# Gemm matmul ordering and bank handling, SSD transposes and decay-matrix computation batched over both chunks, PLE projection evacuated to SBUF

A Trainium2 kernel in Tile, reviewed for correctness before it was run.

## The reference

~~~python
import math
import jax, jax.numpy as jnp
from jax import lax
import numpy as np
D_MODEL = 2048
BATCH = 1
SEQ = 256
DEPTH = 1
PLE_DIM = 256
D_FF = 5632
CONV_WIDTH = D_MODEL
SC_KERNEL = 3
SSD_HEADS = 32
SSD_HEAD_DIM = 64
SSD_WIDTH = SSD_HEADS * SSD_HEAD_DIM
SSD_STATE = 128
SSD_GROUPS = 4
SSD_CONV = 4
CHUNK = 128
SSD_BC = SSD_GROUPS * SSD_STATE
SSD_XBC = SSD_WIDTH + 2 * SSD_BC
MIX_WIDTH = CONV_WIDTH + SSD_WIDTH
IN_COLS = 3 * CONV_WIDTH + SSD_WIDTH + SSD_XBC + SSD_HEADS
EPS = 1e-6
kernel_name = 'hymba_shortconv_ssd_macaron_ple'
def rmsnorm(x, w):
    xf = x.astype(jnp.float32)
    y = xf * lax.rsqrt(jnp.mean(xf * xf, axis=-1, keepdims=True) + EPS)
    return (y * w.astype(jnp.float32)).astype(x.dtype)
def gated_group_rmsnorm(y, z, w):
    g = (y * jax.nn.silu(z.astype(jnp.float32)))
    shp = g.shape
    g = g.reshape(shp[:-1] + (SSD_GROUPS, shp[-1] // SSD_GROUPS))
    g = g * lax.rsqrt(jnp.mean(g * g, axis=-1, keepdims=True) + EPS)
    return g.reshape(shp) * w.astype(jnp.float32)
def causal_dwconv(x, w):
    k = w.shape[0]
    c = x.shape[-1]
    return lax.conv_general_dilated(
        x, w[:, None, :].astype(x.dtype), window_strides=(1,), padding=[(k - 1, 0)],
        dimension_numbers=('NWC', 'WIO', 'NWC'), feature_group_count=c)
def swiglu(x, w_in, w_out):
    g, u = jnp.split(x @ w_in, 2, axis=-1)
    return (jax.nn.silu(g) * u) @ w_out
def segsum_exp(a_cs):
    n = a_cs.shape[-1]
    mask = jnp.tril(jnp.ones((n, n), dtype=bool))
    diff = a_cs[..., :, None] - a_cs[..., None, :]
    return jnp.where(mask, jnp.exp(jnp.where(mask, diff, 0.0)), 0.0)
def ssd_chunked(x, dt, a, bm, cm):
    b, L = x.shape[0], x.shape[1]
    nc = L // CHUNK
    r = SSD_HEADS // SSD_GROUPS
    X = (x * dt[..., None]).reshape(b, nc, CHUNK, SSD_GROUPS, r, SSD_HEAD_DIM)
    A = (dt * a).reshape(b, nc, CHUNK, SSD_GROUPS, r).transpose(0, 1, 3, 4, 2)
    Bc = bm.reshape(b, nc, CHUNK, SSD_GROUPS, SSD_STATE)
    Cc = cm.reshape(b, nc, CHUNK, SSD_GROUPS, SSD_STATE)
    a_cs = jnp.cumsum(A, axis=-1)
    Lmat = segsum_exp(a_cs)
    CB = jnp.einsum('bclgn,bcsgn->bcgls', Cc, Bc)
    y_diag = jnp.einsum('bcgls,bcgrls,bcsgrp->bclgrp', CB, Lmat, X)
    decay_states = jnp.exp(a_cs[..., -1:] - a_cs)
    states = jnp.einsum('bclgn,bcgrl,bclgrp->bcgrpn', Bc, decay_states, X)
    chunk_decay = jnp.exp(a_cs[..., -1])
    def step(s, inp):
        st, dec = inp
        return s * dec[..., None, None] + st, s
    s0 = jnp.zeros((b, SSD_GROUPS, r, SSD_HEAD_DIM, SSD_STATE), jnp.float32)
    _, prev = lax.scan(step, s0, (states.transpose(1, 0, 2, 3, 4, 5), chunk_decay.transpose(1, 0, 2, 3)))
    prev = prev.transpose(1, 0, 2, 3, 4, 5)
    y_off = jnp.einsum('bclgn,bcgrpn,bcgrl->bclgrp', Cc, prev, jnp.exp(a_cs))
    return (y_diag + y_off).reshape(b, L, SSD_HEADS, SSD_HEAD_DIM)
def hybrid_mixer(u, w_in, sc_conv_w, ssd_conv_w, ssd_conv_b, dt_bias, a_log, d_skip, ssd_norm_w, w_out):
    b, L, _ = u.shape
    zall = u @ w_in
    cuts = [CONV_WIDTH, 2 * CONV_WIDTH, 3 * CONV_WIDTH, 3 * CONV_WIDTH + SSD_WIDTH,
            3 * CONV_WIDTH + SSD_WIDTH + SSD_XBC]
    sc_b, sc_c, sc_x, z, xbc, dt_raw = jnp.split(zall, cuts, axis=-1)
    y_a = sc_b * causal_dwconv(sc_c * sc_x, sc_conv_w)
    xbc = jax.nn.silu(causal_dwconv(xbc, ssd_conv_w) + ssd_conv_b.astype(xbc.dtype))
    xs, bm, cm = jnp.split(xbc, [SSD_WIDTH, SSD_WIDTH + SSD_BC], axis=-1)
    f32 = jnp.float32
    dt = jax.nn.softplus(dt_raw.astype(f32) + dt_bias.astype(f32))
    a = -jnp.exp(a_log.astype(f32))
    x4 = xs.astype(f32).reshape(b, L, SSD_HEADS, SSD_HEAD_DIM)
    y = ssd_chunked(x4, dt, a,
                    bm.astype(f32).reshape(b, L, SSD_GROUPS, SSD_STATE),
                    cm.astype(f32).reshape(b, L, SSD_GROUPS, SSD_STATE))
    y = (y + d_skip.astype(f32)[:, None] * x4).reshape(b, L, SSD_WIDTH)
    y_b = gated_group_rmsnorm(y, z, ssd_norm_w).astype(u.dtype)
    return jnp.concatenate([y_a, y_b], axis=-1) @ w_out
def setup_inputs(seed: int = 0) -> dict:
    key = jax.random.key(seed)
    ks = jax.random.split(key, 24)
    f32 = jnp.float32
    def nrm(k, shape, fan_in):
        return jax.random.normal(k, shape, f32) * (fan_in ** -0.5)
    def gain(k, shape):
        return 1.0 + 0.02 * jax.random.normal(k, shape, f32)
    dt0 = jnp.exp(jax.random.uniform(ks[10], (DEPTH, SSD_HEADS), f32, math.log(1e-3), math.log(1e-1)))
    return {
        'x': jax.random.normal(ks[0], (BATCH, SEQ, D_MODEL), f32),
        'p': jax.random.normal(ks[1], (DEPTH, BATCH, SEQ, PLE_DIM), f32),
        'ffn1_norm': gain(ks[2], (DEPTH, D_MODEL)),
        'ffn1_w_in': nrm(ks[3], (DEPTH, D_MODEL, 2 * D_FF), D_MODEL),
        'ffn1_w_out': nrm(ks[4], (DEPTH, D_FF, D_MODEL), D_FF),
        'mix_norm': gain(ks[5], (DEPTH, D_MODEL)),
        'mix_w_in': nrm(ks[6], (DEPTH, D_MODEL, IN_COLS), D_MODEL),
        'sc_conv_w': nrm(ks[7], (DEPTH, SC_KERNEL, CONV_WIDTH), SC_KERNEL),
        'ssd_conv_w': nrm(ks[8], (DEPTH, SSD_CONV, SSD_XBC), SSD_CONV),
        'ssd_conv_b': 0.02 * jax.random.normal(ks[9], (DEPTH, SSD_XBC), f32),
        'ssd_dt_bias': dt0 + jnp.log(-jnp.expm1(-dt0)),
        'ssd_a_log': jnp.log(jax.random.uniform(ks[11], (DEPTH, SSD_HEADS), f32, 1.0, 16.0)),
        'ssd_d': gain(ks[12], (DEPTH, SSD_HEADS)),
        'ssd_norm': gain(ks[13], (DEPTH, SSD_WIDTH)),
        'mix_w_out': nrm(ks[14], (DEPTH, MIX_WIDTH, D_MODEL), MIX_WIDTH),
        'ffn2_norm': gain(ks[15], (DEPTH, D_MODEL)),
        'ffn2_w_in': nrm(ks[16], (DEPTH, D_MODEL, 2 * D_FF), D_MODEL),
        'ffn2_w_out': nrm(ks[17], (DEPTH, D_FF, D_MODEL), D_FF),
        'ple_norm': gain(ks[18], (DEPTH, D_MODEL)),
        'ple_w_gate': nrm(ks[19], (DEPTH, D_MODEL, D_MODEL), D_MODEL),
        'ple_w_proj': nrm(ks[20], (DEPTH, PLE_DIM, D_MODEL), PLE_DIM),
        'final_norm': gain(ks[21], (D_MODEL,)),
    }
def reference(x, p, ffn1_norm, ffn1_w_in, ffn1_w_out, mix_norm, mix_w_in, sc_conv_w, ssd_conv_w,
              ssd_conv_b, ssd_dt_bias, ssd_a_log, ssd_d, ssd_norm, mix_w_out, ffn2_norm, ffn2_w_in,
              ffn2_w_out, ple_norm, ple_w_gate, ple_w_proj, final_norm):
    h = x
    for i in range(DEPTH):
        h = h + 0.5 * swiglu(rmsnorm(h, ffn1_norm[i]), ffn1_w_in[i], ffn1_w_out[i])
        h = h + hybrid_mixer(rmsnorm(h, mix_norm[i]), mix_w_in[i], sc_conv_w[i], ssd_conv_w[i],
                             ssd_conv_b[i], ssd_dt_bias[i], ssd_a_log[i], ssd_d[i], ssd_norm[i],
                             mix_w_out[i])
        h = h + 0.5 * swiglu(rmsnorm(h, ffn2_norm[i]), ffn2_w_in[i], ffn2_w_out[i])
        gate = jax.nn.sigmoid(rmsnorm(h, ple_norm[i]) @ ple_w_gate[i])
        h = h + gate * (p[i] @ ple_w_proj[i])
    return rmsnorm(h, final_norm)
_first_inputs = setup_inputs
def setup_inputs(seed=0):
    import zlib
    import numpy as np
    out = dict(_first_inputs(seed))
    spreads = {}
    factors = {'ffn1_norm': 5.21,
     'ssd_conv_b': 4.121,
     'ssd_d': 200.0,
     'ssd_norm': 122.087,
     'ffn2_norm': 28.257,
     'ple_norm': 200.0,
     'final_norm': 21.022,
     'mix_norm': 3.331,
     'ple_w_gate': 14.617,
     'p': 3.318,
     'ple_w_proj': 3.314}
    for name, (base, spread) in spreads.items():
        noise = np.random.default_rng([zlib.crc32(name.encode()), seed]).standard_normal(out[name].shape)
        drawn = base * np.exp(spread * noise) if base else spread * noise
        out[name] = __import__('jax').numpy.asarray(drawn.astype(out[name].dtype))
    for name, factor in factors.items():
        out[name] = (out[name] * factor).astype(out[name].dtype)
    return out
_narrow_inputs = setup_inputs
def setup_inputs(seed=0):
    out = dict(_narrow_inputs(seed))
    wider = {'ssd_d': 4.15, 'ple_norm': 12.0, 'ple_w_gate': 3.42, 'final_norm': 3.1}
    for name, times in wider.items():
        mean = out[name].mean()
        out[name] = (mean + times * (out[name] - mean)).astype(out[name].dtype)
    return out
_drawn_inputs = setup_inputs
def setup_inputs(seed=0):
    import zlib
    import numpy as np
    out = dict(_drawn_inputs(seed))
    spreads = {}
    factors = {}
    for name, (base, spread) in spreads.items():
        noise = np.random.default_rng([zlib.crc32(name.encode()), seed]).standard_normal(out[name].shape)
        drawn = base * np.exp(spread * noise) if base else spread * noise
        out[name] = __import__('jax').numpy.asarray(drawn.astype(out[name].dtype))
    for name, factor in factors.items():
        out[name] = (out[name] * factor).astype(out[name].dtype)
    return out
~~~

## The kernel before

This version passed the check below.

~~~python
from contextlib import ExitStack
import concourse.bass as bass
import concourse.tile as tile
from concourse import mybir
from concourse.masks import make_identity
from concourse._compat import with_exitstack
F32 = mybir.dt.float32
F32R = mybir.dt.float32r
AF = mybir.ActivationFunctionType
ALU = mybir.AluOpType
PSUM = bass.MemoryType.PSUM
P = 128
T = 256
D = 2048
KD = D // P
DFF = 5632
KF = DFF // P
HEADS = 32
HD = 64
GROUPS = 4
NCH = 2
EPS = 1e-6
KC = 4
NEG = -1.0e30
C_B, C_C, C_X, C_Z, C_XS, C_BM, C_CM, C_DT = 0, 2048, 4096, 6144, 8192, 10240, 10752, 11264
MIX_ORDER = [("bc", i, C_BM + i * P) for i in range(8)]
MIX_ORDER += [("xs", i, C_XS + i * P) for i in range(16)]
SC_ORDER = []
for _j in range(0, 16, 2):
    for _i in (_j, _j + 1):
        SC_ORDER += [("c", _i, C_C + _i * P), ("x", _i, C_X + _i * P)]
    SC_ORDER += [("b", _j, C_B + _j * P), ("b", _j + 1, C_B + (_j + 1) * P)]
Z_ORDER = [("z", i, C_Z + i * P) for i in range(16)]
ALL_ORDER = MIX_ORDER + SC_ORDER + Z_ORDER
S_N1, S_NM, S_N2, S_NP, S_NF, S_SN, S_D = (16 * i for i in range(7))
S_SC = 112
S_CW = S_SC + 48
S_CB = S_CW + 96
S_ALL = S_CB + 24
@with_exitstack
def block_kernel(ctx, tc, xT, pT, small, dtp, w1, o1, wm, wdt, om, w2, o2, wg, wp, out):
    nc = tc.nc
    cst = ctx.enter_context(tc.tile_pool(name="cst", bufs=1))
    blk = ctx.enter_context(tc.tile_pool(name="blk", bufs=6))
    raw = ctx.enter_context(tc.tile_pool(name="raw", bufs=4))
    wsp = ctx.enter_context(tc.tile_pool(name="wsp", bufs=3))
    ev = ctx.enter_context(tc.tile_pool(name="ev", bufs=2))
    tmp = ctx.enter_context(tc.tile_pool(name="tmp", bufs=1))
    acc_p = ctx.enter_context(tc.tile_pool(name="acc_p", bufs=2, space=PSUM))
    aux_p = ctx.enter_context(tc.tile_pool(name="aux_p", bufs=4, space=PSUM))
    V, A, G = nc.vector, nc.scalar, nc.gpsimd
    def aux(name):
        return aux_p.tile([P, 512], F32, tag="aux", name=name)
    warm = cst.tile([P, 1], F32, name="warm")
    V.memset(warm, 0.0)
    A.activation(out=warm, in_=warm, func=AF.Exp)
    h = cst.tile([P, KD, T], F32, name="h")
    sm = cst.tile([P, S_ALL], F32, name="sm")
    nc.scalar.dma_start(out=sm, in_=small)
    dtv = cst.tile([HEADS, 2], F32, name="dtv")
    nc.scalar.dma_start(out=dtv, in_=dtp)
    ident = cst.tile([P, P], F32, name="ident")
    make_identity(nc, ident)
    ones = cst.tile([P, P], F32, name="ones")
    G.memset(ones, 1.0)
    tri = cst.tile([P, P], F32, name="tri")
    G.affine_select(out=tri, in_=ones, pattern=[[1, P]], compare_op=ALU.is_ge, fill=0.0,
                    base=0, channel_multiplier=-1)
    stri = cst.tile([P, P], F32, name="stri")
    G.affine_select(out=stri, in_=ones, pattern=[[-1, P]], compare_op=ALU.is_gt, fill=0.0,
                    base=0, channel_multiplier=1)
    mneg = cst.tile([P, P], F32, name="mneg")
    V.tensor_scalar(out=mneg, in0=stri, scalar1=NEG, scalar2=None, op0=ALU.mult)
    pick = cst.tile([2 * HEADS, HEADS], F32R, name="pick")
    V.tensor_tensor(out=pick, in0=ident[0:2 * HEADS, 0:HEADS], in1=ident[0:2 * HEADS, HEADS:2 * HEADS], op=ALU.add)
    half = cst.tile([P, 2], F32, name="half")
    G.memset(half, -0.5)
    def parts(src, nk, cols):
        w = raw.tile([P, KC, 256], F32, tag="w", name="w")
        nc.sync.dma_start(out=w[:, :nk, :cols], in_=src)
        hi = wsp.tile([P, KC, 256], F32R, tag="hi", name="hi")
        lo = wsp.tile([P, KC, 256], F32R, tag="lo", name="lo")
        with tc.high_priority(44):
            A.copy(out=hi[:, :nk, :cols], in_=w[:, :nk, :cols])
            V.tensor_tensor(out=lo[:, :nk, :cols], in0=w[:, :nk, :cols],
                            in1=hi[:, :nk, :cols].bitcast(F32), op=ALU.subtract)
        return hi, lo
    class Gemm:
        def __init__(self, src, K, rhs, cols=256, one=False, acc=None, twice=True):
            self.src, self.K, self.rhs, self.cols, self.one, self.twice = src, K, rhs, cols, one, twice
            self.acc = acc_p.tile([P, 2, 512], F32, tag="acc", name="acc") if acc is None else acc
        def chunk(self, k0, k1):
            hi, lo = parts(self.src[:, k0:k1, :], k1 - k0, self.cols)
            for j in range(self.cols // P):
                js = slice(j * P, (j + 1) * P)
                order = "HL" * (k1 - k0)
                if k1 - k0 == KC and (k0 % 16 + j == 0 or self.twice and k0 % 16 + j == 9):
                    order = "HHLLHHLL"
                todo, acc, nh, nl = [], self.acc[:, j, :], k0, k0
                for part in order:
                    if part == "H":
                        k, w, nh = nh, hi, nh + 1
                    else:
                        k, w, nl = nl, lo, nl + 1
                    x, a = self.rhs(k), w[:, k - k0, js]
                    if self.one:
                        todo += [(acc[:, 0:T], a, x[:, i:i + T]) for i in ((0, T) if part == "H" else (0,))]
                    elif part == "H":
                        todo.append((acc, a, x))
                    else:
                        todo.append((acc[:, T:], a, x[:, 0:T]))
                for n, (o, a, b) in enumerate(todo):
                    nc.tensor.matmul(o, lhsT=a, rhs=b, start=(k0 == 0 and n == 0),
                                     stop=(k1 == self.K and n == len(todo) - 1))
        def all(self):
            for k0 in range(0, self.K, KC):
                self.chunk(k0, min(k0 + KC, self.K))
            return self.acc
    def gemm(*args, **kw):
        return Gemm(*args, **kw).all()
    def gather(acc, n=2, scale=1.0):
        lo = ev.tile([P, 2, T], F32, tag="elo", name="elo")
        A.mul(out=lo[:, :n, :], in_=acc[:, :n, T:], mul=scale)
        s = ev.tile([P, 2, T], F32, tag="esum", name="esum")
        V.scalar_tensor_tensor(out=s[:, :n, :], in0=acc[:, :n, 0:T], scalar=scale,
                               in1=lo[:, :n, :], op0=ALU.mult, op1=ALU.add)
        return s
    def split(dst, src, w=None):
        if w is None:
            A.copy(out=dst[:, 0:T], in_=src)
            V.tensor_tensor(out=dst[:, T:], in0=src, in1=dst[:, 0:T].bitcast(F32), op=ALU.subtract)
        else:
            A.activation(out=dst[:, 0:T], in_=src, func=AF.Copy, scale=w)
            V.scalar_tensor_tensor(out=dst[:, T:], in0=src, scalar=w,
                                   in1=dst[:, 0:T].bitcast(F32), op0=ALU.mult, op1=ALU.subtract)
    def new_x():
        a = blk.tile([P, 8, 512], F32R, tag="blk", name="xa")
        b = blk.tile([P, 8, 512], F32R, tag="blk", name="xb")
        return lambda k: (a if k < 8 else b)[:, k % 8, :]
    def bc2(r):
        return r.unsqueeze(1).to_broadcast([P, 2, T])
    class Norm:
        def __init__(self, n, tag):
            self.n, self.tag, self.acc, self.more = n, tag, None, None
        def add(self, src, n=2, last=False):
            sq = ev.tile([P, 2, T], F32, tag="sq", name="sq")
            A.activation(out=sq[:, 0:n, :], in_=src, func=AF.Square)
            if last:
                self.more = sq
            elif self.acc is None:
                self.acc = tmp.tile([P, T], F32, tag=self.tag + "a", name="nacc")
                V.tensor_tensor(out=self.acc, in0=sq[:, 0, :], in1=sq[:, 1, :], op=ALU.add)
            else:
                for i in range(n):
                    V.tensor_tensor(out=self.acc, in0=self.acc, in1=sq[:, i, :], op=ALU.add)
        def total(self, src, ps, start, stop):
            for c in range(NCH):
                nc.tensor.matmul(ps[c], lhsT=src[:, c * P:(c + 1) * P], rhs=ones[:, 0:1], start=start, stop=stop)
        def begin(self):
            self.ps = [aux("nps")[:, 0:1] for _ in range(NCH)]
            self.total(self.acc, self.ps, True, False)
        def sums(self):
            v = tmp.tile([P, 2], F32, tag="nv", name="nv", bufs=2)
            if self.more is None:
                ps = aux("nps")
                self.total(self.acc, [ps[:, c:c + 1] for c in range(NCH)], True, True)
                src = [(v, ps[:, 0:2])]
            else:
                self.total(self.more[:, 0, :], self.ps, False, True)
                src = [(v[:, c:c + 1], self.ps[c]) for c in range(NCH)]
            for o, i in src:
                V.tensor_scalar(out=o, in0=i, scalar1=1.0 / self.n, scalar2=EPS, op0=ALU.mult, op1=ALU.add)
            rt = tmp.tile([P, 2], F32, tag="nrt", name="nrt", bufs=2)
            G.tensor_tensor(out=rt, in0=v, in1=half, op=ALU.pow)
            self.rt = rt
        def spread(self, both=False):
            rt = self.rt
            pbs = [aux("npb") for _ in range(2 if both else 1)]
            for pb in pbs:
                for c in range(NCH):
                    nc.tensor.matmul(pb[:, c * P:(c + 1) * P], lhsT=rt[:, c:c + 1].to_broadcast([P, P]),
                                     rhs=ident, start=True, stop=True)
            r = tmp.tile([P, T], F32, tag=self.tag, name="r", bufs=2)
            (A.copy if both else V.tensor_copy)(out=r, in_=pbs[-1][:, 0:T])
            return (pbs[0], r) if both else r
        def finish(self, both=False):
            self.sums()
            return self.spread(both)
    def next_x(src, m, x, wcol, norm):
        norm.add(src)
        if x is not None:
            for i in range(2):
                split(x(m + i), src[:, i, :], sm[:, wcol + m + i:wcol + m + i + 1])
    def ffn(wi, wo, x, norm, wcol_next, begun=()):
        xn, nn, r = None, Norm(D, "rn"), None
        f0 = 0
        for third, nf in enumerate((15, 15, 14)):
            ga = blk.tile([P, 8, 512], F32R, tag="blk", name="ga")
            gb = blk.tile([P, 8, 512], F32R, tag="blk", name="gb")
            gx = lambda k: (ga if k < 8 else gb)[:, k % 8, :]
            held = []
            for f in range(nf):
                acc = begun[f].acc if f0 + f < len(begun) else gemm(wi[f0 + f], KD, x, twice=False)
                held.append((f, gather(acc)))
                if r is None and f == 0:
                    if not begun:
                        norm.sums()
                    continue
                if r is None:
                    r = norm.spread()
                for i, s in held:
                    V.tensor_tensor(out=s, in0=s, in1=bc2(r), op=ALU.mult)
                    sg = ev.tile([P, T], F32, tag="t1", bufs=5, name="sg")
                    A.activation(out=sg, in_=s[:, 0, :], func=AF.Silu)
                    V.tensor_tensor(out=sg, in0=sg, in1=s[:, 1, :], op=ALU.mult)
                    split(gx(i), sg)
                held = []
            if third == 2:
                xn = new_x()
            for m in range(0, KD, 2):
                acc = gemm(wo[m // 2][:, f0:f0 + nf, :], nf, gx, twice=False)
                s = gather(acc, scale=0.5)
                hm = h[:, m:m + 2, :]
                V.tensor_tensor(out=hm, in0=s, in1=hm, op=ALU.add)
                if third == 2:
                    next_x(hm, m, xn, wcol_next, nn)
            f0 += nf
        return xn, nn
    x1 = new_x()
    n1 = Norm(D, "rn")
    first = [Gemm(w1[f], KD, x1) for f in range(2)]
    for k0, k1 in ((0, 2), (2, 4), (4, 8), (8, 12), (12, 16)):
        nc.sync.dma_start(out=h[:, k0:k1, :], in_=xT[:, k0:k1, :])
        for k in range(k0, k1):
            split(x1(k), h[:, k, :], sm[:, S_N1 + k:S_N1 + k + 1])
        for g in first:
            if g is first[1] and k1 == KD:
                for m in range(0, KD, 2):
                    n1.add(h[:, m:m + 2, :])
                n1.sums()
            g.chunk(k0, k1)
    xm, nm = ffn(w1, o1, x1, n1, S_NM, first)
    XT = blk.tile([P, KD, T], F32, tag="blk", name="XT")
    Xd = blk.tile([P, NCH, D], F32, tag="blk", name="Xd")
    ya = [blk.tile([P, 8, 512], F32R, tag="blk", name=f"ya{i}") for i in range(2)]
    BC = tmp.tile([P, 8, T], F32, name="BC")
    def conv(dst, src, wcol, taps, bias=None, func=None):
        c = ev.tile([P, T], F32, tag="t1", bufs=5, name="cv")
        w = lambda i: sm[:, wcol + i:wcol + i + 1]
        t = dst if func is None else c
        if bias is None:
            A.activation(out=t, in_=src, func=AF.Copy, scale=w(taps - 1))
        else:
            A.activation(out=t, in_=src, func=AF.Identity, scale=w(taps - 1), bias=bias)
        for d in range(1, taps):
            V.scalar_tensor_tensor(out=t[:, d:], in0=src[:, :T - d], scalar=w(taps - 1 - d),
                                   in1=t[:, d:], op0=ALU.mult, op1=ALU.add)
        if func is not None:
            A.activation(out=dst, in_=t, func=func)
    def mix_pair(i):
        return gather(gemm(wm[i], KD, xm))
    n, held = 0, []
    for i in range(0, 24, 2):
        held.append((i, mix_pair(n)))
        n += 1
        if i == 0:
            nm.sums()
            continue
        if i == 2:
            rm = nm.spread()
            rm2 = tmp.tile([P, T], F32, name="rm2")
            V.tensor_tensor(out=rm2, in0=rm, in1=rm, op=ALU.mult)
        for i, s in held:
            V.tensor_tensor(out=s, in0=s, in1=bc2(rm), op=ALU.mult)
            for j in range(2):
                kind, q, _ = MIX_ORDER[i + j]
                ch = q if kind == "xs" else 16 + q
                dst = XT[:, q, :] if kind == "xs" else BC[:, q, :]
                conv(dst, s[:, j, :], S_CW + 4 * ch, 4, bias=sm[:, S_CB + ch:S_CB + ch + 1], func=AF.Silu)
        held = []
    s = gather(gemm(wdt, KD, xm, cols=P), n=1)
    dx = ev.tile([HEADS, T], F32, tag="t1", bufs=5, name="dx")
    V.tensor_tensor(out=dx, in0=s[:HEADS, 0, :], in1=rm[:HEADS, :], op=ALU.mult)
    V.tensor_scalar(out=dx, in0=dx, scalar1=dtv[:, 0:1], scalar2=None, op0=ALU.add)
    e = ev.tile([HEADS, T], F32, tag="t1", bufs=5, name="e")
    A.activation(out=e, in_=dx, func=AF.Abs)
    A.activation(out=e, in_=e, func=AF.Exp, scale=-1.0)
    an = tmp.tile([HEADS, 1], F32, name="an")
    A.activation(out=an, in_=dtv[:, 1:2], func=AF.Exp)
    V.tensor_scalar(out=an, in0=an, scalar1=-1.0, scalar2=None, op0=ALU.mult)
    sr = ev.tile([HEADS, T], F32, tag="t1", bufs=5, name="sr")
    V.tensor_scalar(out=sr, in0=e, scalar1=2.0, scalar2=None, op0=ALU.add)
    V.reciprocal(out=sr, in_=sr)
    V.tensor_tensor(out=sr, in0=sr, in1=e, op=ALU.mult)
    V.tensor_tensor(out=e, in0=sr, in1=sr, op=ALU.mult)
    po = ev.tile([HEADS, T], F32, tag="t1", bufs=5, name="po")
    V.tensor_scalar(out=po, in0=e, scalar1=1.0 / 17, scalar2=None, op0=ALU.mult)
    for k in range(7, 0, -1):
        V.scalar_tensor_tensor(out=po, in0=po, scalar=1.0 / (2 * k + 1), in1=e, op0=ALU.add, op1=ALU.mult)
    V.scalar_tensor_tensor(out=po, in0=po, scalar=1.0, in1=sr, op0=ALU.add, op1=ALU.mult)
    V.tensor_scalar(out=dx, in0=dx, scalar1=0.0, scalar2=None, op0=ALU.max)
    dt = ev.tile([HEADS, T], F32, tag="t1", bufs=5, name="dt")
    V.scalar_tensor_tensor(out=dt, in0=po, scalar=2.0, in1=dx, op0=ALU.mult, op1=ALU.add)
    dA = ev.tile([HEADS, T], F32, tag="t1", bufs=5, name="dA")
    V.tensor_scalar(out=dA, in0=dt, scalar1=an, scalar2=None, op0=ALU.mult)
    def ssd_group(g):
        ps = aux("cb")
        for c in range(NCH):
            cs = slice(c * P, (c + 1) * P)
            nc.tensor.matmul(ps[:, cs], lhsT=BC[:, g, cs], rhs=BC[:, 4 + g, cs], start=True, stop=True)
        nc.tensor.transpose(ps[:, T:T + P], BC[:, g, 0:P], ident)
        CB = tmp.tile([P, 3, P], F32, tag="CB", bufs=2, name="CB")
        A.copy(out=CB.rearrange("p c l -> p (c l)"), in_=ps[:, 0:3 * P])
        for c in range(NCH):
            ps = aux("xt")
            for j in range(4):
                nc.tensor.transpose(ps[:, j * P:(j + 1) * P], XT[:, 4 * g + j, c * P:(c + 1) * P], ident)
            V.tensor_tensor(
                out=Xd[:, c, g * 512:(g + 1) * 512].rearrange("p (h d) -> p h d", d=HD),
                in0=ps.rearrange("p (h d) -> p h d", d=HD),
                in1=dtT[:, c, 0, g * 8:(g + 1) * 8].unsqueeze(2).to_broadcast([P, 8, HD]),
                op=ALU.mult)
        xe = ev.tile([P, 512], F32, tag="xe", bufs=1, name="xe")
        V.tensor_tensor(
            out=xe.rearrange("p (h d) -> p h d", d=HD),
            in0=Xd[:, 0, g * 512:(g + 1) * 512].rearrange("p (h d) -> p h d", d=HD),
            in1=dec[:, g * 8:(g + 1) * 8].unsqueeze(2).to_broadcast([P, 8, HD]),
            op=ALU.mult)
        ps = aux("st")
        nc.tensor.matmul(ps, lhsT=CB[:, 2, :], rhs=xe, start=True, stop=True)
        st = ev.tile([P, 512], F32, tag="st", bufs=1, name="st")
        A.copy(out=st, in_=ps)
        return CB, st
    def ssd_heads(g, hh, CB, st):
        abs_ = []
        for i in range(4):
            hd = 8 * g + 4 * hh + i
            if i % 2 == 0:
                abs_.append(aux("ab").rearrange("p (h c l) -> p h c l", h=2, c=NCH))
            nc.tensor.matmul(abs_[-1][:, i % 2], lhsT=pick[:, hd:hd + 1].to_broadcast([2 * HEADS, P]),
                             rhs=sums, start=True, stop=True)
        yp = aux("yp").rearrange("p (a c l) -> p a c l", a=2, c=NCH)
        for c in range(NCH):
            L = ev.tile([P, 4, P], F32, tag="L", name="L")
            for i in range(4):
                hd = 8 * g + 4 * hh + i
                V.scalar_tensor_tensor(out=L[:, i, :], in0=abs_[i // 2][:, i % 2, c, :], scalar=acs[:, c, hd:hd + 1],
                                       in1=mneg, op0=ALU.subtract, op1=ALU.add)
            A.activation(out=L, in_=L, func=AF.Exp)
            V.tensor_tensor(out=L, in0=L, in1=CB[:, c, :].unsqueeze(1).to_broadcast([P, 4, P]),
                            op=ALU.mult)
            if c == 1:
                E = ev.tile([P, 4, P], F32, tag="E", bufs=1, name="E")
                for i in range(2):
                    A.activation(out=E[:, 2 * i:2 * i + 2, :], in_=abs_[i][:, :, 1, :], func=AF.Exp)
                V.tensor_tensor(out=E, in0=E, in1=BC[:, 4 + g, P:T].unsqueeze(1).to_broadcast([P, 4, P]),
                                op=ALU.mult)
            for i in range(4):
                f = (4 * hh + i) * HD
                o = yp[(i % 2) * HD:(i % 2 + 1) * HD, i // 2, c, :]
                nc.tensor.matmul(o, lhsT=Xd[:, c, g * 512 + f:g * 512 + f + HD], rhs=L[:, i, :],
                                 start=True, stop=(c == 0))
                if c == 1:
                    nc.tensor.matmul(o, lhsT=st[:, f:f + HD], rhs=E[:, i, :], start=False, stop=True)
        for a in range(2):
            j = 4 * g + 2 * hh + a
            V.scalar_tensor_tensor(
                out=XT[:, j, :], in0=XT[:, j, :], scalar=sm[:, S_D + j:S_D + j + 1],
                in1=yp[:, a].rearrange("p c l -> p (c l)"), op0=ALU.mult, op1=ALU.add)
    def token_major():
        ps = aux("dtT")
        for c in range(NCH):
            for i, t in enumerate((dt, dA, dA)):
                nc.tensor.transpose(ps[:, (3 * c + i) * HEADS:(3 * c + i + 1) * HEADS],
                                    t[:, c * P:(c + 1) * P], ident[:HEADS, :HEADS])
        dtT = tmp.tile([P, NCH, 3, HEADS], F32, name="dtT")
        V.tensor_copy(out=dtT.rearrange("p c i h -> p (c i h)"), in_=ps[:, 0:6 * HEADS])
        ps = aux("cs")
        for c in range(NCH):
            nc.tensor.matmul(ps[:, c * HEADS:(c + 1) * HEADS], lhsT=tri, rhs=dtT[:, c, 1, :], start=True, stop=True)
        for c in range(NCH):
            nc.tensor.matmul(ps[0:2 * HEADS, T + c * P:T + (c + 1) * P],
                             lhsT=dtT[:, c, 1:3, :].rearrange("p i h -> p (i h)"), rhs=tri,
                             start=True, stop=True)
        nc.tensor.matmul(ps[:, 2 * HEADS:3 * HEADS], lhsT=stri, rhs=dtT[:, 0, 1, :], start=True, stop=True)
        acs = tmp.tile([P, NCH, HEADS], F32, name="acs")
        V.tensor_copy(out=acs.rearrange("p c h -> p (c h)"), in_=ps[:, 0:2 * HEADS])
        sums = tmp.tile([2 * HEADS, T], F32R, name="sums")
        A.copy(out=sums, in_=ps[0:2 * HEADS, T:])
        V.tensor_tensor(out=sums[HEADS:, :], in0=ps[HEADS:2 * HEADS, T:], in1=sums[HEADS:, :].bitcast(F32),
                        op=ALU.subtract)
        dec = tmp.tile([P, HEADS], F32, name="dec")
        A.activation(out=dec, in_=ps[:, 2 * HEADS:3 * HEADS], func=AF.Exp)
        return dtT, acs, dec, sums
    for j in range(0, 16, 2):
        cvs = ev.tile([P, 2, T], F32, tag="cvs", bufs=1, name="cvs")
        for i in range(2):
            s = mix_pair(n)
            n += 1
            v = ev.tile([P, T], F32, tag="t1", bufs=5, name="v")
            V.tensor_tensor(out=v, in0=s[:, 0, :], in1=s[:, 1, :], op=ALU.mult)
            V.tensor_tensor(out=v, in0=v, in1=rm2, op=ALU.mult)
            conv(cvs[:, i, :], v, S_SC + 3 * (j + i), 3)
            if j == 0 and i == 0:
                dtT, acs, dec, sums = token_major()
        s = mix_pair(n)
        n += 1
        V.tensor_tensor(out=cvs, in0=cvs, in1=s, op=ALU.mult)
        V.tensor_tensor(out=cvs, in0=cvs, in1=bc2(rm), op=ALU.mult)
        for i in range(2):
            split(ya[(j + i) // 8][:, (j + i) % 8, :], cvs[:, i, :])
        g, hh = j // 4, j // 2 % 2
        if hh == 0:
            gst = ssd_group(g)
        ssd_heads(g, hh, *gst)
    yb = []
    def group_norm(g, ng):
        rg = ng.spread()
        if g % 2 == 0:
            yb.append(blk.tile([P, 8, 512], F32R, tag="blk", name=f"yb{g}"))
        for j in range(4 * g, 4 * g + 4):
            yn = ev.tile([P, T], F32, tag="t1", bufs=5, name="yn")
            V.scalar_tensor_tensor(out=yn, in0=XT[:, j, :], scalar=sm[:, S_SN + j:S_SN + j + 1], in1=rg,
                                   op0=ALU.mult, op1=ALU.mult)
            split(yb[j // 8][:, j % 8, :], yn)
    late = None
    for g in range(GROUPS):
        ng = Norm(512, "rg")
        for a in range(2):
            j = 4 * g + 2 * a
            s = mix_pair(n)
            n += 1
            if late is not None and a == 0:
                late[1].sums()
            elif late is not None:
                group_norm(*late)
            V.tensor_tensor(out=s, in0=s, in1=bc2(rm), op=ALU.mult)
            A.activation(out=s, in_=s, func=AF.Silu)
            V.tensor_tensor(out=XT[:, j:j + 2, :], in0=XT[:, j:j + 2, :], in1=s, op=ALU.mult)
            ng.add(XT[:, j:j + 2, :])
        late = (g, ng)
    x2, n2 = new_x(), Norm(D, "rn")
    ym = lambda k: (ya + yb)[k // 8][:, k % 8, :]
    for m in range(0, KD, 2):
        g = Gemm(om[m // 2], 2 * KD, ym)
        for k0 in range(0, 2 * KD, KC):
            if m == 0 and k0 == 8:
                late[1].sums()
            if m == 0 and k0 == 16:
                group_norm(*late)
            g.chunk(k0, k0 + KC)
        s = gather(g.acc)
        hm = h[:, m:m + 2, :]
        V.tensor_tensor(out=hm, in0=s, in1=hm, op=ALU.add)
        next_x(hm, m, x2, S_N2, n2)
    xp, np_ = ffn(w2, o2, x2, n2, S_NP)
    nf, rp = Norm(D, "rn"), None
    pin = ev.tile([P, 2, T], F32, tag="xe", bufs=1, name="pin")
    G.dma_start(out=pin, in_=pT)
    px = blk.tile([P, 2, 512], F32R, tag="blk", name="px")
    for k in range(2):
        split(px[:, k, :], pin[:, k, :])
    hw = blk.tile([P, KD, T], F32, tag="blk", name="hw")
    POOL = 5
    for m in range(0, KD, 2):
        tail = m == KD - 2
        proj = lambda: gemm(wp[m // 2], 2, lambda k: px[:, k, :], one=True,
                            acc=aux("pr").rearrange("p (j t) -> p j t", j=2))
        pr = proj() if tail else None
        for q in range(2 if tail else 1):
            n = 1 if tail else 2
            acc = gemm(wg[m // 2][:, :, q * P:(q + n) * P], KD, xp, cols=n * P, one=tail)
            if rp is None:
                np_.sums()
            if pr is None:
                pr = proj()
            if rp is None:
                rp = np_.spread()
            if tail and q == 1:
                nf.begin()
            if tail:
                s = ev.tile([P, 2, T], F32, tag="esum", name="esum")
                V.tensor_tensor(out=s[:, 0, :], in0=acc[:, 0, 0:T], in1=rp, op=ALU.mult)
            else:
                s = gather(acc)
                V.tensor_tensor(out=s, in0=s, in1=bc2(rp), op=ALU.mult)
            s = s[:, 0:n, :]
            A.activation(out=s, in_=s, func=AF.Sigmoid)
            V.tensor_tensor(out=s, in0=s, in1=pr[:, q:q + n, :], op=ALU.mult)
            hm = h[:, m + q:m + q + n, :]
            V.tensor_tensor(out=hm, in0=s, in1=hm, op=ALU.add)
            nf.add(hm, n, last=tail and q == 1)
            for i in range(m + q, m + q + n):
                if i < POOL:
                    A.activation(out=hw[:, i, :], in_=h[:, i, :], func=AF.Copy,
                                 scale=sm[:, S_NF + i:S_NF + i + 1])
    pb, rf = nf.finish(both=True)
    for i in range(POOL):
        G.tensor_tensor(out=hw[:, i, :], in0=hw[:, i, :], in1=rf, op=ALU.mult)
        if i in (1, POOL - 1):
            i0 = 0 if i == 1 else 2
            nc.scalar.dma_start(out=out[:, i0:i + 1, :], in_=hw[:, i0:i + 1, :])
    for i in range(POOL, KD):
        V.scalar_tensor_tensor(out=h[:, i, :], in0=h[:, i, :], scalar=sm[:, S_NF + i:S_NF + i + 1],
                               in1=pb[:, 0:T], op0=ALU.mult, op1=ALU.mult)
        if i in (5, 7, 10, 13, 15):
            i0 = {5: POOL, 7: 6, 10: 8, 13: 11, 15: 14}[i]
            nc.sync.dma_start(out=out[:, i0:i + 1, :], in_=h[:, i0:i + 1, :])
def _layout(inp):
    import numpy as np
    c = np.ascontiguousarray
    def tiled(w):
        k, n = w.shape
        return c(w.reshape(k // P, P, n // 256, 256).transpose(2, 1, 0, 3))
    def gated(w):
        k = w.shape[0]
        return c(w.reshape(k // P, P, 2, KF, P).transpose(3, 1, 0, 2, 4)).reshape(KF, P, k // P, 256)
    def feat(v, per=1):
        v = np.asarray(v).reshape(per, -1, P)
        return v.transpose(2, 1, 0).reshape(P, -1)
    a = {k: np.asarray(v) for k, v in inp.items()}
    wm = a["mix_w_in"][0]
    cols = np.concatenate([np.arange(s, s + P) for _, _, s in ALL_ORDER])
    wdt = np.concatenate([wm[:, C_DT:C_DT + HEADS], wm[:, C_DT - 96:C_DT]], axis=1)
    small = np.concatenate(
        [feat(a[k]) for k in ("ffn1_norm", "mix_norm", "ffn2_norm", "ple_norm", "final_norm", "ssd_norm")]
        + [feat(np.repeat(a["ssd_d"].reshape(-1), HD)), feat(a["sc_conv_w"][0], 3),
           feat(a["ssd_conv_w"][0], 4), feat(a["ssd_conv_b"])], axis=1)
    return {
        "xT": c(a["x"][0].T.reshape(KD, P, T).transpose(1, 0, 2)),
        "pT": c(a["p"][0, 0].T.reshape(2, P, T).transpose(1, 0, 2)),
        "small": c(small),
        "dtp": c(np.stack([a["ssd_dt_bias"][0], a["ssd_a_log"][0]], axis=1)),
        "w1": gated(a["ffn1_w_in"][0]),
        "o1": tiled(a["ffn1_w_out"][0]),
        "wm": tiled(wm[:, cols]),
        "wdt": c(wdt.reshape(KD, P, P).transpose(1, 0, 2)),
        "om": tiled(a["mix_w_out"][0]),
        "w2": gated(a["ffn2_w_in"][0]),
        "o2": tiled(a["ffn2_w_out"][0]),
        "wg": tiled(a["ple_w_gate"][0]),
        "wp": tiled(a["ple_w_proj"][0]),
    }
def kernel(**inputs):
    import numpy as np
    import concourse.bacc as bacc
    from concourse.bass_utils import run_bass_kernel_spmd
    arrays = _layout(inputs)
    nc = bacc.Bacc("TRN2", target_bir_lowering=False, num_devices=1)
    args = [nc.dram_tensor(f"in_{k}", v.shape, F32, kind="ExternalInput").ap() for k, v in arrays.items()]
    args.append(nc.dram_tensor("out_y", (P, KD, T), F32, kind="ExternalOutput").ap())
    with tile.TileContext(nc) as tc:
        block_kernel(tc, *args)
    r = run_bass_kernel_spmd(nc, [{f"in_{k}": v for k, v in arrays.items()}], core_ids=[0])
    y = np.asarray(r.results[0]["out_y"])
    return np.ascontiguousarray(y.transpose(2, 1, 0)).reshape(1, T, D)
~~~

## The change

The change lets each `Gemm` choose which weight chunks run their high and low parts in pairs through a `doubles` tuple, and lets a caller supply a list of PSUM banks instead of one tile. In the SSD stage, the two chunks' transposes go to two banks before either is scaled. The decay matrix `L` is built, exponentiated and multiplied for both chunks in one tile. The PLE projection uses the same wide two-half matmul as the other products, in two auxiliary banks, and is summed into SBUF so that its banks are freed early.

~~~diff
--- before.py
+++ after.py
@@ -85,19 +85,20 @@
             V.tensor_tensor(out=lo[:, :nk, :cols], in0=w[:, :nk, :cols],
                             in1=hi[:, :nk, :cols].bitcast(F32), op=ALU.subtract)
         return hi, lo
     class Gemm:
-        def __init__(self, src, K, rhs, cols=256, one=False, acc=None, twice=True):
-            self.src, self.K, self.rhs, self.cols, self.one, self.twice = src, K, rhs, cols, one, twice
-            self.acc = acc_p.tile([P, 2, 512], F32, tag="acc", name="acc") if acc is None else acc
+        def __init__(self, src, K, rhs, cols=256, one=False, acc=None, doubles=(0, 4)):
+            self.src, self.K, self.rhs, self.cols, self.one, self.doubles = src, K, rhs, cols, one, doubles
+            self.acc = acc_p.tile([P, 2, 512], F32, tag="acc", name="acc") if acc is None else None
+            self.banks = [self.acc[:, j, :] for j in range(2)] if acc is None else acc
         def chunk(self, k0, k1):
             hi, lo = parts(self.src[:, k0:k1, :], k1 - k0, self.cols)
             for j in range(self.cols // P):
                 js = slice(j * P, (j + 1) * P)
                 order = "HL" * (k1 - k0)
-                if k1 - k0 == KC and (k0 % 16 + j == 0 or self.twice and k0 % 16 + j == 9):
+                if k1 - k0 == KC and k0 % 16 // 2 + j in self.doubles:
                     order = "HHLLHHLL"
-                todo, acc, nh, nl = [], self.acc[:, j, :], k0, k0
+                todo, acc, nh, nl = [], self.banks[j], k0, k0
                 for part in order:
                     if part == "H":
                         k, w, nh = nh, hi, nh + 1
                     else:
@@ -199,9 +200,9 @@
             gb = blk.tile([P, 8, 512], F32R, tag="blk", name="gb")
             gx = lambda k: (ga if k < 8 else gb)[:, k % 8, :]
             held = []
             for f in range(nf):
-                acc = begun[f].acc if f0 + f < len(begun) else gemm(wi[f0 + f], KD, x, twice=False)
+                acc = begun[f].acc if f0 + f < len(begun) else gemm(wi[f0 + f], KD, x, doubles=(f % 2,))
                 held.append((f, gather(acc)))
                 if r is None and f == 0:
                     if not begun:
                         norm.sums()
@@ -217,9 +218,9 @@
                 held = []
             if third == 2:
                 xn = new_x()
             for m in range(0, KD, 2):
-                acc = gemm(wo[m // 2][:, f0:f0 + nf, :], nf, gx, twice=False)
+                acc = gemm(wo[m // 2][:, f0:f0 + nf, :], nf, gx, doubles=(0,))
                 s = gather(acc, scale=0.5)
                 hm = h[:, m:m + 2, :]
                 V.tensor_tensor(out=hm, in0=s, in1=hm, op=ALU.add)
                 if third == 2:
@@ -310,15 +311,16 @@
             nc.tensor.matmul(ps[:, cs], lhsT=BC[:, g, cs], rhs=BC[:, 4 + g, cs], start=True, stop=True)
         nc.tensor.transpose(ps[:, T:T + P], BC[:, g, 0:P], ident)
         CB = tmp.tile([P, 3, P], F32, tag="CB", bufs=2, name="CB")
         A.copy(out=CB.rearrange("p c l -> p (c l)"), in_=ps[:, 0:3 * P])
-        for c in range(NCH):
-            ps = aux("xt")
+        pst = [aux("xt") for _ in range(NCH)]
+        for c in range(NCH):
             for j in range(4):
-                nc.tensor.transpose(ps[:, j * P:(j + 1) * P], XT[:, 4 * g + j, c * P:(c + 1) * P], ident)
+                nc.tensor.transpose(pst[c][:, j * P:(j + 1) * P], XT[:, 4 * g + j, c * P:(c + 1) * P], ident)
+        for c in range(NCH):
             V.tensor_tensor(
                 out=Xd[:, c, g * 512:(g + 1) * 512].rearrange("p (h d) -> p h d", d=HD),
-                in0=ps.rearrange("p (h d) -> p h d", d=HD),
+                in0=pst[c].rearrange("p (h d) -> p h d", d=HD),
                 in1=dtT[:, c, 0, g * 8:(g + 1) * 8].unsqueeze(2).to_broadcast([P, 8, HD]),
                 op=ALU.mult)
         xe = ev.tile([P, 512], F32, tag="xe", bufs=1, name="xe")
         V.tensor_tensor(
@@ -338,28 +340,26 @@
             if i % 2 == 0:
                 abs_.append(aux("ab").rearrange("p (h c l) -> p h c l", h=2, c=NCH))
             nc.tensor.matmul(abs_[-1][:, i % 2], lhsT=pick[:, hd:hd + 1].to_broadcast([2 * HEADS, P]),
                              rhs=sums, start=True, stop=True)
-        yp = aux("yp").rearrange("p (a c l) -> p a c l", a=2, c=NCH)
-        for c in range(NCH):
-            L = ev.tile([P, 4, P], F32, tag="L", name="L")
+        L = ev.tile([P, NCH, 4, P], F32, tag="L", bufs=1, name="L")
+        for c in range(NCH):
             for i in range(4):
                 hd = 8 * g + 4 * hh + i
-                V.scalar_tensor_tensor(out=L[:, i, :], in0=abs_[i // 2][:, i % 2, c, :], scalar=acs[:, c, hd:hd + 1],
-                                       in1=mneg, op0=ALU.subtract, op1=ALU.add)
-            A.activation(out=L, in_=L, func=AF.Exp)
-            V.tensor_tensor(out=L, in0=L, in1=CB[:, c, :].unsqueeze(1).to_broadcast([P, 4, P]),
-                            op=ALU.mult)
-            if c == 1:
-                E = ev.tile([P, 4, P], F32, tag="E", bufs=1, name="E")
-                for i in range(2):
-                    A.activation(out=E[:, 2 * i:2 * i + 2, :], in_=abs_[i][:, :, 1, :], func=AF.Exp)
-                V.tensor_tensor(out=E, in0=E, in1=BC[:, 4 + g, P:T].unsqueeze(1).to_broadcast([P, 4, P]),
-                                op=ALU.mult)
+                V.scalar_tensor_tensor(out=L[:, c, i, :], in0=abs_[i // 2][:, i % 2, c, :],
+                                       scalar=acs[:, c, hd:hd + 1], in1=mneg, op0=ALU.subtract, op1=ALU.add)
+        E = ev.tile([P, 4, P], F32, tag="E", bufs=1, name="E")
+        for i in range(2):
+            A.activation(out=E[:, 2 * i:2 * i + 2, :], in_=abs_[i][:, :, 1, :], func=AF.Exp)
+        A.activation(out=L, in_=L, func=AF.Exp)
+        V.tensor_tensor(out=E, in0=E, in1=BC[:, 4 + g, P:T].unsqueeze(1).to_broadcast([P, 4, P]), op=ALU.mult)
+        V.tensor_tensor(out=L, in0=L, in1=CB[:, 0:NCH, :].unsqueeze(2).to_broadcast([P, NCH, 4, P]), op=ALU.mult)
+        yp = aux("yp").rearrange("p (a c l) -> p a c l", a=2, c=NCH)
+        for c in range(NCH):
             for i in range(4):
                 f = (4 * hh + i) * HD
                 o = yp[(i % 2) * HD:(i % 2 + 1) * HD, i // 2, c, :]
-                nc.tensor.matmul(o, lhsT=Xd[:, c, g * 512 + f:g * 512 + f + HD], rhs=L[:, i, :],
+                nc.tensor.matmul(o, lhsT=Xd[:, c, g * 512 + f:g * 512 + f + HD], rhs=L[:, c, i, :],
                                  start=True, stop=(c == 0))
                 if c == 1:
                     nc.tensor.matmul(o, lhsT=st[:, f:f + HD], rhs=E[:, i, :], start=False, stop=True)
         for a in range(2):
@@ -461,20 +461,26 @@
     for k in range(2):
         split(px[:, k, :], pin[:, k, :])
     hw = blk.tile([P, KD, T], F32, tag="blk", name="hw")
     POOL = 5
+    def proj(m):
+        banks = [aux("pr") for _ in range(2)]
+        Gemm(wp[m // 2], 2, lambda k: px[:, k, :], acc=banks).all()
+        pr = ev.tile([P, 2, T], F32, tag="E", bufs=1, name="prs")
+        for j in range(2):
+            A.copy(out=pr[:, j, :], in_=banks[j][:, T:])
+            V.tensor_tensor(out=pr[:, j, :], in0=pr[:, j, :], in1=banks[j][:, 0:T], op=ALU.add)
+        return pr
     for m in range(0, KD, 2):
         tail = m == KD - 2
-        proj = lambda: gemm(wp[m // 2], 2, lambda k: px[:, k, :], one=True,
-                            acc=aux("pr").rearrange("p (j t) -> p j t", j=2))
-        pr = proj() if tail else None
+        pr = proj(m) if tail else None
         for q in range(2 if tail else 1):
             n = 1 if tail else 2
             acc = gemm(wg[m // 2][:, :, q * P:(q + n) * P], KD, xp, cols=n * P, one=tail)
             if rp is None:
                 np_.sums()
             if pr is None:
-                pr = proj()
+                pr = proj(m)
             if rp is None:
                 rp = np_.spread()
             if tail and q == 1:
                 nf.begin()
~~~

## The check

The check is the build for the chip, then a run in the instruction-level simulator with its race detector on. The run must end, and the outputs must be finite and agree with the reference within bounds. The ways it can end:

A. it passes
B. a data race: two accesses to the same memory (SBUF, PSUM or DRAM) that nothing orders, a PSUM bank conflict among them
C. a semaphore race: a wait that different increments can meet, or an increment or clear that is not ordered with a wait and can change what the wait sees
D. deadlock or hang: instructions wait on each other for ever, whether the build finds the cycle, the simulator stops, or the run times out
E. NaN or inf turns up in an output or on the way
F. wrong values: finite, but they differ from the reference by more than the check allows
G. a read of memory that was never written or still holds another tile's data, or an access out of bounds
H. the build refuses the kernel: no space, an operand or instruction that the hardware rules do not allow, or a check of the builder such as low-precision accumulation
I. the chip stops the program with an error

## The review, before the run

**Gemm order.** `k0 % 16 // 2 + j in self.doubles` parses as `((k0 % 16) // 2 + j) in ...`. With KC = 4 the values are 0, 2, 4, 6 plus `j`, so `(0, 4)` picks k0 % 16 = 0 and 8 at j = 0, and `(f % 2,)` picks k0 = 0 at j = 0 or 1. `HHLLHHLL` still advances `nh` and `nl` through the same four k. The first item is always H, over the full 512 columns with `start`. In `one` mode it covers the only 256 columns used. No stale PSUM columns are accumulated. No `twice=` caller remains.

**Gemm banks.** `self.acc` is None only when banks are passed in. The one such caller, `proj`, ignores the return value of `.all()`. `begun[f].acc` and `g.acc` still name real tiles. With `cols=P`, only bank 0 is written and read.

**PSUM slots.** `acc_p` takes 2×2 banks and `aux_p` takes 4, which fills all 8. Live `aux` tiles in program order:
- `ssd_group`: `cb`, then two `xt`, then `st`, at most 4 even with no early release.
- `ssd_heads`: two `ab` plus `yp`, 3.
- PLE at m = 0: `nps`, two `pr`, `npb`, 4.
- Tail: `proj(14)` is evacuated before the end. `nf.begin()` holds two and `spread(both=True)` adds two, 4.

Every tile's release depends only on earlier program work, so no slot cycle appears.

**SBUF slots.** `L` goes from two buffers of 2 KiB to one of `[P, 2, 4, P]`, 4 KiB, so the total is unchanged. Tag `E` holds either `[P,4,P]` or `prs` `[P,2,T]`, both 2 KiB. With `bufs=1`, the next `L`, `E` or `prs` waits for the previous readers. Those are the `yp` matmuls or the `in1=pr[:, q:q + n, :]` multiply, all earlier in the code.

**Decay matrix.** All eight slices `L[:, c, i, :]` are written before `A.activation(out=L, in_=L, func=AF.Exp)`. `CB[:, 0:NCH, :].unsqueeze(2)` is `[P,2,1,P]`, broadcast over heads to `[P,2,4,P]`, which gives chunk c the right CB block and excludes the transposed B in slot 2. That is three free dimensions; the Trainium skill's page on DVE scalar operands and state describes the tensor-tensor layout as three 3-D patterns, and the partition count is carried separately. The mask still drives the entries of `L` whose partition is above their column to exp(-1e30) = 0.

**yp accumulation.** Each c = 1 `start=True` matmul is immediately followed by its `st`/`E` partner. A later head's `start` in the same bank clears only bits, after the partner has added. The Trainium skill's PSUM page says first_mm clears bits and not data. Tile orders same-bank accesses within one tensor, so this sequence is preserved, as before.

**PSUM readers.** In `ssd_heads`, VectorE and ScalarE both read `abs_`, as they did before. Tile serialises same-bank pairs of two engines within one tensor. In `proj`, the VectorE add also depends on the ScalarE copy through `pr`. No GpSimd or DMA access touches PSUM.

**Projection.** Bank j holds hi·x_hi in columns 0:T and hi·x_lo + lo·x_hi in T:. The copy of `banks[j][:, T:]` plus the add of `banks[j][:, 0:T]` gives the same three terms as before. The add has only one PSUM input. Both j halves of `prs` are written before the `in1=pr[:, q:q + n, :]` multiply reads them. `px[:, k, :]` is fully written at 512 columns by `split`.

**Transposes.** Each `pst[c]` is filled with four 128-column blocks before its full read. `dtT` and `Xd` indexing is unchanged.

**Numerics.** Only fp32 summation order differs.

**Least trusted place.** The three-free-dimension multiply of `L` by broadcast `CB` is a new operand form here. The four-slot `aux` accounting in the tail comes next. Both close on counting.

A 0.91, B 0.02, C 0.01, D 0.02, E 0.005, F 0.015, G 0.005, H 0.015, I 0.0
Forecast: A

## The result

The version passed the check. It also gave the right result on a Trainium2 chip.

## Which parts matter

Each of these was run through the same check:

- the change without its part at lines 314 to 357 (from `for c in range(NCH):`) of the kernel before: was refused by the build ("IndexError: too many indices for AP: access pattern is 3-dimensional, but 4 were indexed /   line 560, in kernel: block_kernel(tc, *args) /   line 416, in block_kernel: ssd_heads(g, hh, *gst)")
- the change without its part at lines 465 to 476 (from `for m in range(0, KD, 2):`) of the kernel before: was refused by the build ("AssertionError: matmul output partition dimension mismatch: expected 128 (lhsT free dimension), but got 2 /   line 467, in <lambda>: proj = lambda: gemm(wp[m // 2], 2, lambda k: px[:, k, :], one=True, /   line 121, in gemm: return Gemm(*args, **kw).all()")

## Why

The version passed, so the argument is that at each changed place the order, the counts and the shapes still fit.

**Chunk order.** `k0 % 16 // 2 + j in self.doubles` selects only which weight chunks use `HHLLHHLL`. In either string `nh` and `nl` walk the same k, so the same products accumulate. The guard `k1 - k0 == KC` carries weight. The projection has K = 2 and default `doubles=(0, 4)`, so at k0 = 0, j = 0 the value is 0 and matches. Without the guard the eight-letter order would run to k = 2 and 3, past the two rows of `px` (not run). The (0, 2) chunk of the first two Gemms is protected the same way.

**Bank list.** `self.banks = [self.acc[:, j, :] for j in range(2)] if acc is None else acc` changes what a caller must pass. The run without the part at lines 465 to 476 kept the old lambda, which hands over one rearranged three-dimensional view. `banks[j]` then indexes its partition dimension and leaves `[2, 256]`. That fits "expected 128 (lhsT free dimension), but got 2". The new `banks = [aux("pr") for _ in range(2)]` supplies two `[P, 512]` tiles.

**Projection sum.** `A.copy(out=pr[:, j, :], in_=banks[j][:, T:])` moves the low half out first. The add that follows reads `pr` and `banks[j][:, 0:T]`, so it has one PSUM input and depends on the copy through `pr`. The same three products are summed as before. Adding both halves straight from PSUM would break the one-PSUM-input rule (not run).

**Decay matrix.** Both chunks' eight slices of `L` are written before the single `A.activation(out=L, in_=L, func=AF.Exp)`. Had that call stayed in the c loop, its first pass would have read the unwritten chunk 1 and its second would have exponentiated chunk 0 again (not run). `CB[:, 0:NCH, :].unsqueeze(2)` pairs chunk c with its own CB block and leaves out the transposed B in slot 2. The build accepted this multiply with three free dimensions. The run without the part at lines 314 to 357 left the old `[P, 4, P]` tile facing the new `rhs=L[:, c, i, :]`, and the build refused it with "access pattern is 3-dimensional, but 4 were indexed".

**Slots.** `aux_p` has four. `ssd_group` needs at most `cb`, two `xt` and `st`. `ssd_heads` needs two `ab` and `yp`. The first PLE trip needs `nps`, two `pr` and `npb`. The end needs two from `nf.begin()` and two from `spread`. Each earlier holder is released by readers that stand earlier in the code. `L` at one buffer of 4 KiB replaces two of 2 KiB. `E` and `prs` are both 2 KiB under one tag with `bufs=1`, so a new tile waits for readers that stand earlier in the code.

**yp.** In chunk 1 each `start=True` matmul is followed at once by its `start=False` partner on the same `o`. No other start on that bank stands between them in the code.

**Not settled.** Both reduced runs stopped at the build, so they show only that edits must travel together. They test no ordering, slot count or numerics. The `doubles` and transpose edits were not run alone. No run shows whether any of this is faster.

## On a chip

A simulator pass alone leaves open real engine timing; the PSUM page of the Trainium skill says that has_written bits persist between kernels on a core. In the code, each accumulation group opens with a `start=True` matmul over the columns it uses. The version also gave the right result on a Trainium2 chip, which settles the question for that run.

## The review in hindsight

The forecast of A was right. The deciding steps were the slot counts, at most four `aux` tiles at each stage, and the check that all eight slices of `L` are written before the single Exp.

The least-trusted place was well chosen. The multiply of `L` by the broadcast `CB` was a new operand form, and the build accepted it.

The review also checked that the only caller passing `acc` is `proj`, and that all eight slices `L[:, c, i, :]` are written. The two reduced runs broke where one side of these couplings was left old.

One thin spot: on the order string it said that `HHLLHHLL` "still advances `nh` and `nl` through the same four k". It did not work out that the `proj` call, with two k, matches `doubles` at k0 = 0, j = 0 and is saved only by `k1 - k0 == KC`.

## What to carry to other kernels

When a helper's argument changes from one tensor view to a list of views, check every caller, because indexing a view takes its partition dimension first; here an old caller was refused with a partition count of 2. When a tile gains a dimension, follow it to every reader, since one old allocation with a new four-index read stopped the build. When work on two chunks is batched, count the PSUM tiles live at once against the pool. When a sum is moved out of PSUM, keep at most one PSUM tensor input per VectorE instruction.
